# Reworked tail of the FFN: last down-projection step, final norm and output store split by token tile

A Trainium2 kernel in raw Bass, reviewed for correctness before it was run.

## The reference

~~~python
import math
import jax, jax.numpy as jnp
from jax import lax
import numpy as np
D_MODEL = 2048
BATCH = 1
SEQ = 256
DEPTH = 1
RET_HEADS = 8
RET_DK = 128
RET_DV = 256
RET_CHUNK = 128
ROPE_BASE = 10000.0
MOBA_HEADS = 16
MOBA_HD = 128
MOBA_BLOCK = 256
MOBA_TOPK = 3
MOBA_Q_CHUNK = 64
D_FF = 5632
CONV_WIDTH = 3
NORM_EPS = 1e-6
GN_EPS = 1e-5
RET_QK_W = RET_HEADS * RET_DK
RET_V_W = RET_HEADS * RET_DV
MOBA_W = MOBA_HEADS * MOBA_HD
IN_SPLITS = (RET_QK_W, RET_QK_W, RET_V_W, RET_V_W, MOBA_W, MOBA_W, MOBA_W, D_MODEL, D_MODEL)
IN_WIDTH = sum(IN_SPLITS)
IN_OFFSETS = [int(o) for o in np.cumsum(IN_SPLITS)[:-1]]
kernel_name = "hybrid_retention_moba_convffn_block"
def rms_norm(x, w):
    xf = x.astype(jnp.float32)
    y = xf * lax.rsqrt(jnp.mean(xf * xf, axis=-1, keepdims=True) + NORM_EPS)
    return (y * w.astype(jnp.float32)).astype(x.dtype)
def rotary(x, pos):
    half = x.shape[-1] // 2
    inv = ROPE_BASE ** (-jnp.arange(half, dtype=jnp.float32) / half)
    ang = pos.astype(jnp.float32)[:, None] * inv[None, :]
    cos = jnp.cos(ang)[None, :, None, :]
    sin = jnp.sin(ang)[None, :, None, :]
    x1, x2 = x[..., :half], x[..., half:]
    return jnp.concatenate([x1 * cos - x2 * sin, x1 * sin + x2 * cos], axis=-1)
def retention(q, k, v):
    B, S, H, dk = q.shape
    dv = v.shape[-1]
    C = RET_CHUNK
    N = S // C
    f32 = jnp.float32
    log_g = jnp.log1p(-jnp.exp2(-5.0 - jnp.arange(H, dtype=f32)))
    q = q.astype(f32).reshape(B, N, C, H, dk)
    k = (k.astype(f32) * (dk ** -0.5)).reshape(B, N, C, H, dk)
    v = v.astype(f32).reshape(B, N, C, H, dv)
    idx = jnp.arange(C)
    diff = idx[:, None] - idx[None, :]
    dec = jnp.where(diff[None] >= 0,
                    jnp.exp(jnp.maximum(diff, 0).astype(f32)[None] * log_g[:, None, None]), 0.0)
    s = jnp.einsum('bnihd,bnjhd->bnhij', q, k) * dec[None, None]
    inner = jnp.einsum('bnhij,bnjhe->bnihe', s, v)
    zeta = jnp.exp((C - 1 - idx).astype(f32)[None, :] * log_g[:, None])
    kv = jnp.einsum('bnjhd,bnjhe->bnhde', k * zeta.T[None, None, :, :, None], v)
    g_chunk = jnp.exp(C * log_g)[None, :, None, None]
    def step(R, kv_n):
        return R * g_chunk + kv_n, R
    _, R_prev = lax.scan(step, jnp.zeros((B, H, dk, dv), f32), jnp.moveaxis(kv, 1, 0))
    R_prev = jnp.moveaxis(R_prev, 0, 1)
    xi = jnp.exp((idx + 1).astype(f32)[None, :] * log_g[:, None])
    cross = jnp.einsum('bnihd,bnhde->bnihe', q * xi.T[None, None, :, :, None], R_prev)
    return (inner + cross).reshape(B, S, H, dv)
def group_norm_heads(o):
    mu = jnp.mean(o, axis=-1, keepdims=True)
    var = jnp.mean(jnp.square(o - mu), axis=-1, keepdims=True)
    return (o - mu) * lax.rsqrt(var + GN_EPS)
def moba_attention(q, k, v):
    B, S, H, hd = q.shape
    dtype = q.dtype
    nb = -(-S // MOBA_BLOCK)
    pad = nb * MOBA_BLOCK - S
    kp = jnp.pad(k, ((0, 0), (0, pad), (0, 0), (0, 0))).reshape(B, nb, MOBA_BLOCK, H, hd)
    vp = jnp.pad(v, ((0, 0), (0, pad), (0, 0), (0, 0))).reshape(B, nb, MOBA_BLOCK, H, hd)
    k_mean = jnp.mean(kp.astype(jnp.float32), axis=2)
    kbh = jnp.transpose(kp, (0, 3, 1, 2, 4))
    vbh = jnp.transpose(vp, (0, 3, 1, 2, 4))
    n_sel = min(MOBA_TOPK, nb - 1)
    scale = 1.0 / math.sqrt(hd)
    QC = MOBA_Q_CHUNK
    nq = S // QC
    qc = jnp.moveaxis(q.reshape(B, nq, QC, H, hd), 1, 0)
    b_ix = jnp.arange(B)[:, None, None, None]
    h_ix = jnp.arange(H)[None, :, None, None]
    def step(args):
        qi, ci = args
        q_pos = ci * QC + jnp.arange(QC)
        qblk = (ci * QC) // MOBA_BLOCK
        k_own = lax.dynamic_index_in_dim(kp, qblk, axis=1, keepdims=False)
        v_own = lax.dynamic_index_in_dim(vp, qblk, axis=1, keepdims=False)
        k_pos = qblk * MOBA_BLOCK + jnp.arange(MOBA_BLOCK)
        s_own = jnp.einsum('bqhd,bkhd->bhqk', qi, k_own).astype(jnp.float32) * scale
        s_own = jnp.where((k_pos[None, :] <= q_pos[:, None])[None, None], s_own, -jnp.inf)
        if n_sel > 0:
            gate = jnp.einsum('bqhd,bnhd->bhqn', qi.astype(jnp.float32), k_mean)
            gate = jnp.where((jnp.arange(nb) < qblk)[None, None, None], gate, -jnp.inf)
            _, sel = lax.top_k(gate, n_sel)
            valid = sel < qblk
            k_sel = kbh[b_ix, h_ix, sel]
            v_sel = vbh[b_ix, h_ix, sel]
            s_sel = jnp.einsum('bqhd,bhqskd->bhqsk', qi, k_sel).astype(jnp.float32) * scale
            s_sel = jnp.where(valid[..., None], s_sel, -jnp.inf).reshape(B, H, QC, n_sel * MOBA_BLOCK)
            p = jax.nn.softmax(jnp.concatenate([s_own, s_sel], axis=-1), axis=-1).astype(dtype)
            p_own = p[..., :MOBA_BLOCK]
            p_sel = p[..., MOBA_BLOCK:].reshape(B, H, QC, n_sel, MOBA_BLOCK)
            o = (jnp.einsum('bhqk,bkhd->bqhd', p_own, v_own)
                 + jnp.einsum('bhqsk,bhqskd->bqhd', p_sel, v_sel))
        else:
            p_own = jax.nn.softmax(s_own, axis=-1).astype(dtype)
            o = jnp.einsum('bhqk,bkhd->bqhd', p_own, v_own)
        return o
    out = lax.map(step, (qc, jnp.arange(nq)))
    return jnp.moveaxis(out, 0, 1).reshape(B, S, H, hd)
def token_mixer(u, w_in, ret_w_o, moba_w_o, w_out):
    B, S, _ = u.shape
    dtype = u.dtype
    proj = u @ w_in
    rq, rk, rv, rg, mq, mk, mv, ga, gb = jnp.split(proj, IN_OFFSETS, axis=-1)
    pos = jnp.arange(S)
    rq = rotary(rq.astype(jnp.float32).reshape(B, S, RET_HEADS, RET_DK), pos)
    rk = rotary(rk.astype(jnp.float32).reshape(B, S, RET_HEADS, RET_DK), pos)
    o_ret = group_norm_heads(retention(rq, rk, rv.reshape(B, S, RET_HEADS, RET_DV)))
    o_ret = (jax.nn.silu(rg.astype(jnp.float32)) * o_ret.reshape(B, S, RET_V_W)).astype(dtype)
    y_ret = o_ret @ ret_w_o
    o_moba = moba_attention(mq.reshape(B, S, MOBA_HEADS, MOBA_HD),
                            mk.reshape(B, S, MOBA_HEADS, MOBA_HD),
                            mv.reshape(B, S, MOBA_HEADS, MOBA_HD))
    y_moba = o_moba.reshape(B, S, MOBA_W) @ moba_w_o
    merged = jax.nn.sigmoid(ga) * y_ret + jax.nn.sigmoid(gb) * y_moba
    return merged @ w_out
def conv_ffn(u, w_up, conv_w, conv_b, w_down):
    S = u.shape[1]
    h = u @ w_up
    hp = jnp.pad(h, ((0, 0), (CONV_WIDTH - 1, 0), (0, 0)))
    h = sum(hp[:, i:i + S] * conv_w[i] for i in range(CONV_WIDTH)) + conv_b
    a, b = jnp.split(h, 2, axis=-1)
    return (jax.nn.silu(a) * b) @ w_down
def setup_inputs(seed: int = 0) -> dict:
    key = jax.random.key(seed)
    ks = jax.random.split(key, 18)
    f32 = jnp.float32
    L, D = DEPTH, D_MODEL
    def nrm(k, shape, scale):
        return jax.random.normal(k, shape, f32) * scale
    return {
        "x": nrm(ks[0], (BATCH, SEQ, D), 1.0),
        "c": nrm(ks[1], (BATCH, D), 1.0),
        "ada_w": nrm(ks[2], (L, D, 6 * D), 0.01),
        "ada_b": nrm(ks[3], (L, 6 * D), 0.01),
        "mix_norm_pre": 1.0 + nrm(ks[4], (L, D), 0.05),
        "mix_norm_post": 1.0 + nrm(ks[5], (L, D), 0.05),
        "w_in": nrm(ks[6], (L, D, IN_WIDTH), D ** -0.5),
        "ret_w_o": nrm(ks[7], (L, RET_V_W, D), RET_V_W ** -0.5),
        "moba_w_o": nrm(ks[8], (L, MOBA_W, D), MOBA_W ** -0.5),
        "w_out": nrm(ks[9], (L, D, D), D ** -0.5),
        "ffn_norm_pre": 1.0 + nrm(ks[10], (L, D), 0.05),
        "ffn_norm_post": 1.0 + nrm(ks[11], (L, D), 0.05),
        "ffn_w_up": nrm(ks[12], (L, D, 2 * D_FF), D ** -0.5),
        "ffn_conv_w": nrm(ks[13], (L, CONV_WIDTH, 2 * D_FF), CONV_WIDTH ** -0.5),
        "ffn_conv_b": nrm(ks[14], (L, 2 * D_FF), 0.01),
        "ffn_w_down": nrm(ks[15], (L, D_FF, D), D_FF ** -0.5),
    }
def reference(x, c, ada_w, ada_b, mix_norm_pre, mix_norm_post, w_in, ret_w_o, moba_w_o, w_out,
              ffn_norm_pre, ffn_norm_post, ffn_w_up, ffn_conv_w, ffn_conv_b, ffn_w_down):
    c_act = jax.nn.silu(c)
    for l in range(DEPTH):
        mod = c_act @ ada_w[l] + ada_b[l]
        sh1, sc1, g1, sh2, sc2, g2 = [m[:, None, :] for m in jnp.split(mod, 6, axis=-1)]
        u = rms_norm(x, mix_norm_pre[l]) * (1.0 + sc1) + sh1
        y = token_mixer(u, w_in[l], ret_w_o[l], moba_w_o[l], w_out[l])
        x = x + (1.0 + g1) * rms_norm(y, mix_norm_post[l])
        u = rms_norm(x, ffn_norm_pre[l]) * (1.0 + sc2) + sh2
        y = conv_ffn(u, ffn_w_up[l], ffn_conv_w[l], ffn_conv_b[l], ffn_w_down[l])
        x = x + (1.0 + g2) * rms_norm(y, ffn_norm_post[l])
    return x
_drawn_inputs = setup_inputs
def setup_inputs(seed=0):
    import zlib
    import numpy as np
    out = dict(_drawn_inputs(seed))
    spreads = {}
    factors = {'ffn_conv_b': 7.379}
    for name, (base, spread) in spreads.items():
        noise = np.random.default_rng([zlib.crc32(name.encode()), seed]).standard_normal(out[name].shape)
        drawn = base * np.exp(spread * noise) if base else spread * noise
        out[name] = __import__('jax').numpy.asarray(drawn.astype(out[name].dtype))
    for name, factor in factors.items():
        out[name] = (out[name] * factor).astype(out[name].dtype)
    return out
~~~

## The kernel before

This version passed the check below.

Parts that the change does not touch are left out, as marked.

~~~python
import math
from contextlib import ExitStack
import numpy as np
import concourse.bass as bass
from concourse import mybir
F32 = mybir.dt.float32
F32R = mybir.dt.float32r
ALU = mybir.AluOpType
ACT = mybir.ActivationFunctionType
AX = mybir.AxisListType
P = 128
SEQ, D = 256, 2048
T = SEQ // P
KT = D // P
RET_HEADS, RET_DK, RET_DV = 8, 128, 256
MOBA_HEADS, MOBA_HD = 16, 128
D_FF = 5632
NORM_EPS, GN_EPS = 1e-6, 1e-5
ROPE_BASE = 10000.0
NC = 512
KB = 4
HB = 8
SETH = 4
COL_RQ, COL_RK, COL_RV, COL_RG, COL_MQ, COL_MK, COL_MV, COL_GA, COL_GB = (
    0, 1024, 2048, 4096, 6144, 8192, 10240, 12288, 14336)
RET_SETS = RET_HEADS // SETH
MOBA_SETS = MOBA_HEADS // SETH
G_FIRST = 3
FIRST_COLS = (COL_RV, COL_RQ, COL_RK)
FIRST_BANKS = (2, 0, 4)
G_MOBA = 6 * RET_SETS
G_GA = G_MOBA + 4 * MOBA_SETS
G_RETO = G_GA + 4
G_MOBAO = G_RETO + 4
G_OUT = G_MOBAO + 4
G_UP = G_OUT + 4
UPS = D_FF // (2 * P)
G_DOWN = G_UP + UPS
DOWNS = D_FF // (KB * P)
ADA_BG = 256
ADA_CHUNKS = 4 * D // ADA_BG
MASKED = -1.7e38
def hybrid_block(nc, x, c, ada_w, ada_b, mix_norm_pre, mix_norm_post, w_in, ret_w_o, moba_w_o, w_out,
# ... lines 44 to 46 left out
    def sb(name, shape, dt=F32, stack=ctx):
        return stack.enter_context(nc.sbuf_tensor(name, shape, dt))
    def sem(name):
        return ctx.enter_context(nc.semaphore(name))
# ... lines 51 to 59 left out
    with ctx:
# ... lines 61 to 143 left out
        ps = ctx.enter_context(nc.psum_tensor("ps", [P, 8, NC], F32))
# ... lines 145 to 215 left out
        gain_col = sem("gain_col")
        gain_diag = sem("gain_diag")
        gain_spread = sem("gain_spread")
        gain_ready = sem("gain_ready")
        x_back = sem("x_back")
        y_squared = sem("y_squared")
        y_gained = sem("y_gained")
        x2_ready = sem("x2_ready")
        x2_squared = sem("x2_squared")
        rstd_diag = sem("rstd_diag")
        x2_turned = sem("x2_turned")
        x2_normed = sem("x2_normed")
        row_spread = sem("row_spread")
        row_ready = sem("row_ready")
        u2_ready = sem("u2_ready")
        mod2 = sem("mod2")
        pad_set = sem("pad_set")
        up_low = sem("up_low")
        up_sum = sem("up_sum")
        conv_step = sem("conv_step")
        a_ready = sem("a_ready")
        g_ready = sem("g_ready")
        g_high = sem("g_high")
        g_split = sem("g_split")
        y2_squared = sem("y2_squared")
        y2_gained = sem("y2_gained")
        out_ready = sem("out_ready")
        stored = sem("stored")
        block = ctx.enter_context(nc.Block())
        diag_rstd, rstd_row = gT[:, 42, :], gT[:, 43, :]
        vectors = (c[0], mix_norm_pre[0], ffn_norm_pre[0], ada_b[0, 0:D], ada_b[0, D:2 * D], ada_b[0, 3 * D:4 * D],
                   ada_b[0, 4 * D:5 * D])
        def wait(engine, semaphore, value):
            if not isinstance(value, int) or value > 0:
                engine.wait_ge(semaphore, value)
        def moba_out_of_psum(s, g):
            return ((mqk_nat, 4 * s + 2), (mqk_nat, 4 * s + 4), (mv_ready, 2 * s + 2), (gate_ready, 2 * s + 2))[g]
        def out_of_psum(G):
            if G < 0:
                return None
            if G < G_MOBA:
                s, g = divmod(G, 6)
                if G == 1:
                    return rv_ready, 2
                if G == 2:
                    return rot_ready, 2
                return ((rot_ready, 4 * s + 2), (rot_ready, 4 * s + 4), (rv_ready, 4 * s + 2),
                        (rv_ready, 4 * s + 4), (rg_ready, 2 * s + 1), (rg_ready, 2 * s + 2))[g]
            if G < G_GA:
# ... lines 265 to 271 left out
        def _(sp):
            for n in range(4):
                sp.dma_start(rows[n * KT:(n + 1) * KT, :], vectors[n].rearrange("(k p) -> k p", p=P)).then_inc(rows_in, 16)
            def first_chunk(kb, which, n):
                for b in range(4):
                    wait(sp, ada1_step, KT * (n - 1) + KB * (b + 1))
                    sp.dma_start(ada_first[:, b, :, :], w_tile(ada_w, b, kb * NC + which * D)).then_inc(ada1_in[b], 16)
            for kb in range(KT // KB):
                first_chunk(kb, 0, 2 * kb)
                if kb == 0:
                    for t in range(T):
                        sp.dma_start(x_sb[:, t, :], x[0, t * P:(t + 1) * P, :]).then_inc(x_in[t], 16)
                for g, col in enumerate(FIRST_COLS):
                    if g == 1:
                        first_chunk(kb, 1, 2 * kb + 1)
                    m_ = G_FIRST * kb + g
                    wait(sp, split_ready, 2 * (m_ - 4) + 2)
                    sp.dma_start(stage[:, m_ % 4, :, :], w_tile(w_in, kb, col)).then_inc(loaded[m_ % 4], 16)
            def load(w, G, col):
                for b in range(4):
                    sp.wait_ge(split_ready, 8 * G - 8 + 2 * b + 2)
                    sp.dma_start(stage[:, b, :, :], w_tile(w, b, col)).then_inc(loaded[b], 16)
            for s in range(RET_SETS):
                for g, col in enumerate((COL_RQ + s * NC, COL_RK + s * NC, COL_RV + s * 2 * NC,
                                         COL_RV + s * 2 * NC + NC, COL_RG + s * 2 * NC, COL_RG + s * 2 * NC + NC)):
                    if 6 * s + g >= G_FIRST:
                        load(w_in, 6 * s + g, col)
            with sp.Fori(0, MOBA_SETS) as s:
                for g, col in enumerate((COL_MQ, COL_MK, COL_MV, COL_GB)):
                    load(w_in, G_MOBA + 4 * s + g, col + s * NC)
            for w, G0, col in ((w_in, G_GA, COL_GA), (ret_w_o, G_RETO, 0), (moba_w_o, G_MOBAO, 0), (w_out, G_OUT, 0)):
                with sp.Fori(0, 4) as n:
                    load(w, G0 + n, col + n * NC)
            up = ffn_w_up[0].rearrange("(k p) (c n) -> p k c n", p=P, c=2)
            with sp.Fori(0, UPS) as j:
                for b in range(4):
                    sp.wait_ge(split_ready, 8 * (G_UP + j) - 8 + 2 * b + 2)
                    for half in range(2):
                        sp.dma_start(stage[:, b, :, half * 2 * P:(half + 1) * 2 * P],
                                     up[:, b * KB:(b + 1) * KB, half, bass.ds(j * 2 * P, 2 * P)]).then_inc(loaded[b], 16)
            down = ffn_w_down[0].rearrange("(k p) n -> p k n", p=P)
            with sp.Fori(0, DOWNS) as kb:
                for n in range(4):
                    sp.wait_ge(split_ready, 8 * (G_DOWN + kb) - 8 + 2 * n + 2)
                    sp.dma_start(stage[:, n, :, :],
                                 down[:, bass.ds(kb * KB, KB), n * NC:(n + 1) * NC]).then_inc(loaded[n], 16)
            for t in range(T):
                for n in range(4):
                    sp.wait_ge(out_ready, 4 * t + n + 1)
                    sp.dma_start(out[0, t * P:(t + 1) * P, n * NC:(n + 1) * NC],
                                 y_gain[:, t, n * NC:(n + 1) * NC]).then_inc(stored, 16)
            sp.wait_ge(stored, 16 * 4 * T)
        @block.gpsimd
        def _(pool):
            pool.memset(ones[:, :], 1.0).then_inc(ones_set, 1)
            for n, src in enumerate((mix_norm_post[0], ffn_norm_post[0], ada_b[0, 2 * D:3 * D], ada_b[0, 5 * D:6 * D])):
                pool.dma_start(post_rows[n * KT:(n + 1) * KT, :],
                              src.rearrange("(k p) -> k p", p=P)).then_inc(post_rows_in, 16)
            for n in range(3):
                pool.dma_start(conv_rows[:, n, :], ffn_conv_w[0, n].rearrange("(k p) -> k p", p=P)).then_inc(post_rows_in, 16)
            pool.dma_start(conv_rows[:, 3, :], ffn_conv_b[0].rearrange("(k p) -> k p", p=P)).then_inc(post_rows_in, 16)
            bg = ada_w[0].rearrange("(k p) n -> p k n", p=P)
            def chunk(j):
                for q in range(4):
                    if isinstance(j, int) and 4 * j + q == 0:
                        pool.wait_ge(ada1_cols, 8)
                    elif not isinstance(j, int) or 4 * j + q > 1:
                        pool.wait_ge(ada_step, 16 * j + 4 * q - 4)
                    pool.dma_start(ada_ring[:, q % 2, :, :],
                                   bg[:, q * KB:(q + 1) * KB, bass.ds(j * ADA_BG + 2 * D, ADA_BG)]
                                   ).then_inc(ada_in[q % 2], 16)
            chunk(0)
            with pool.Fori(1, ADA_CHUNKS) as j:
                chunk(j)
        @block.tensor
        def _(pe):
            def multiply(kt, bank, slot, k):
                for t in range(T):
                    acc = ps[:, bank + t, :]
# ... lines 351 to 356 left out
            def product(G, parity, out_before=None, lhs_phase=None, side=None):
                for h in range(HB):
                    if h == 0 and out_before is not None:
                        pe.wait_ge(*out_before)
                    if lhs_phase is not None:
                        pe.wait_ge(lhs_ready, 8 * lhs_phase + h + 1)
                    pe.wait_ge(split_ready, 8 * G + h + 1)
                    for k in range(2):
                        last = multiply(2 * h + k, 2 * parity, h % 4, k)
                    last.then_inc(used, 1)
                    if side is not None:
                        side(h)
# ... lines 369 to 383 left out
            def turn_x():
                pe.wait_ge(x_scaled, 2)
                for pair in range(KT // 2):
                    wait(pe, xT_ready, pair - 3)
                    turn(pair % 4, [x_sb[:, t, (2 * pair + k) * P:(2 * pair + k + 1) * P]
                                    for k in range(2) for t in range(T)]).then_inc(x_turned, 1)
            pe.wait_ge(ones_set, 1)
            def sum_first(n, which):
                wait(pe, ada1_cols, n - 1)
                pe.wait_ge(ada1_step, KT * (n + 1))
                for i in range(4):
# ... lines 395 to 398 left out
            def grow_first(kb):
                for g in range(G_FIRST):
                    for half in range(2):
                        n = 2 * (G_FIRST * kb + g) + half
                        pe.wait_ge(lhs_ready, 2 * kb + half + 1)
                        pe.wait_ge(split_ready, n + 1)
                        if n == 4:
                            pe.wait_ge(cols_ready, 4)
                        for k in range(2):
                            kt = KB * kb + 2 * half + k
                            last = multiply(kt, FIRST_BANKS[g], n % 4, k)
                        last.then_inc(used, 1)
                        if (g, half) == (2, 0) and kb + 1 < KT // KB:
                            sum_first(2 * kb + 2, 0)
# ... lines 413 to 570 left out
            pe.wait_ge(merge_kept, 4)
            pe.wait_ge(gain_ready, 4)
            for pair in range(3):
                turn_x2(pair)
            pe.wait_ge(rstd_diag, 2)
            pe.matmul(ps[:, 7, 0:SEQ], ones[:, :], diag_rstd, start=True, stop=True).then_inc(row_spread, 1)
            turn_x2(3)
            def up_product(j, parity, first):
                G = G_UP + j
                for h in range(HB):
                    if h == 0:
                        if first and parity == 0:
                            pe.wait_ge(y_gained, 8)
                        elif first:
                            pe.wait_ge(gain_ready, 5)
                        else:
                            pe.wait_ge(up_sum, j - 1)
                    if first and parity == 0:
                        pe.wait_ge(lhs_ready, 8 * 4 + h + 1)
                    pe.wait_ge(split_ready, 8 * G + h + 1)
                    for k in range(2):
                        kt = 2 * h + k
                        for ct in range(4):
                            pe.matmul(ps[:, 4 * parity + ct, :], w_high[:, h % 4, k, ct * P:(ct + 1) * P], lhs[:, kt, :],
                                      start=kt == 0, stop=False)
                            last = pe.matmul(ps[:, 4 * parity + ct, 0:SEQ], w_low[:, h % 4, k, ct * P:(ct + 1) * P],
                                             lhs[:, kt, 0:SEQ], start=False, stop=kt == KT - 1)
                    last.then_inc(used, 1)
                    if first and parity == 0 and h < 4:
                        turn_x2(4 + h)
# ... lines 601 to 611 left out
            def down_step(kb, parity, first=False, final=False):
                G = G_DOWN + kb
                for h in range(HB):
                    n = h // 2
                    if h < 2:
                        pe.wait_ge(g_split, 2 * kb + h + 1)
                    if first and h == 0:
                        pe.wait_ge(up_sum, UPS - 1)
                    if first and h == 4:
                        pe.wait_ge(up_sum, UPS)
                    pe.wait_ge(split_ready, 8 * G + h + 1)
                    for k in range(2):
                        kk = 2 * (h % 2) + k
                        for t in range(T):
                            acc = ps[:, 2 * n + t, :]
                            hi = g_lhs[:, parity, kk, t * P:(t + 1) * P]
                            lo = g_lhs[:, parity, kk, SEQ + t * P:SEQ + (t + 1) * P]
                            pe.matmul(acc, hi, w_high[:, h % 4, k, :], start=first and kk == 0, stop=False)
                            pe.matmul(acc, hi, w_low[:, h % 4, k, :], start=False, stop=False)
                            last = pe.matmul(acc, lo, w_high[:, h % 4, k, :], start=False, stop=final and kk == 3)
                    last.then_inc(used, 1)
            down_step(0, 0, first=True)
            with pe.Fori(0, (DOWNS - 3) // 2) as i:
                down_step(2 * i + 1, 1)
                down_step(2 * i + 2, 0)
            down_step(DOWNS - 2, 1)
            down_step(DOWNS - 1, 0, final=True)
        @block.scalar
        def _(act):
            def high_part(n, slot, h, load_count):
                if h % 2 == 0:
                    act.wait_ge(loaded[slot], load_count)
                wait(act, used, n - 3)
                act.activation(w_high[:, h % 4, :, :], stage[:, slot, 2 * (h % 2):2 * (h % 2) + 2, :],
                               ACT.Copy).then_inc(high_ready, 1)
            def group(G, side=None, loads=None):
                for h in range(HB):
                    high_part(8 * G + h, h // 2, h, 16 * (G + 1 if loads is None else loads))
                    if side is not None:
                        side(h)
            def lhs_pair(phase, i, src, G_before):
                wait(act, used, 8 * G_before + i + 1)
                act.activation(lhs[:, 2 * i:2 * i + 2, 0:SEQ], src[:, 2 * i:2 * i + 2, :], ACT.Copy
                               ).then_inc(lhs_high, 1)
            def load_root_table():
                act.wait_ge(ones_set, 1)
                act.activation(spare_root[:, :], ones[:, 0:1], ACT.Sqrt).then_inc(root_loaded, 1)
            def root_of_norm(k):
                act.wait_ge(norm_mean, k + 1)
                act.activation(rstd[:, :], rstd[:, :], ACT.Sqrt).then_inc(norm_root, 1)
            act.dma_start(ident[:, :], identity[:, :]).then_inc(ident_in, 16)
            for n in range(4, 7):
                act.dma_start(rows[n * KT:(n + 1) * KT, :], vectors[n].rearrange("(k p) -> k p", p=P)).then_inc(rows_in, 16)
            act.wait_ge(cols_turned, 1)
            act.activation(c_act[:, :], ps[:, 4, 0:KT], ACT.Silu).then_inc(cols_ready, 1)
            act.activation(cols[:, :], ps[:, 4, 0:7 * KT], ACT.Copy).then_inc(cols_ready, 1)
            junk = src_b[:, 0:8, :].rearrange("p k n -> p (k n)")
            for t in range(T):
                act.wait_ge(x_in[t], 16)
                if t:
                    act.wait_ge(squared, t)
                act.activation(junk, x_sb[:, t, :], ACT.Square, accum_out=squares[:, t, 0:1]).then_inc(squared, 1)
            root_of_norm(0)
            act.wait_ge(norm_inv, 1)
            for t in range(T):
                act.activation(x_sb[:, t, :], x_sb[:, t, :], ACT.Copy, scale=rstd[:, t:t + 1]).then_inc(x_scaled, 1)
            for i in range(KT // 2):
                act.wait_ge(x_turned, i + 1)
                act.activation(src_a[:, 2 * i:2 * i + 2, :], ps[:, i % 4, :].rearrange("p (k n) -> p k n", k=2),
                               ACT.Copy).then_inc(xT_ready, 1)
            act.wait_ge(cols_turned, 2)
            act.activation(post_cols[:, :], ps[:, 5, 352:352 + 4 * KT], ACT.Copy).then_inc(cols_ready, 1)
            act.activation(conv_cols[:, :, :], ps[:, 5, 0:352].rearrange("p (n k) -> p n k", n=4), ACT.Copy
                           ).then_inc(cols_ready, 1)
            def keep_v(n, done, bank):
                act.wait_ge(used, done)
                wait(act, ret_summed, n // 2 * 2)
                for t in range(T):
                    act.activation(v_ret[:, t, n % 2 * NC:(n % 2 + 1) * NC], ps[:, bank + t, :], ACT.Copy
# ... lines 691 to 703 left out
            def ret_side(G):
                def side(h):
                    for s in range(RET_SETS):
                        g = G - 6 * s
                        if (g, h) in ((3, 7), (4, 2)):
                            n = 2 * s + g - 3
                            act.wait_ge(rqk_turned, n + 1)
                            wait(act, ret_scored, s)
                            act.activation((qT_ret, kT_ret)[g - 3][:, :, :],
                                           ps[:, 4:6, :].rearrange("p b (h n) -> p (b h) n", h=2),
                                           ACT.Copy).then_inc(rqk_ready, 1)
                        if h == 3 and g in (3, 4) and G > G_FIRST:
                            keep_v(2 * s + g - 3, 8 * G, 2 * ((G - 1) % 2))
                        if (g, h) in ((5, 0), (5, 5)):
                            n = 2 * s + h // 5
                            act.wait_ge(gn_var, n + 1)
                            act.activation(inv_std[:, :], inv_std[:, :], ACT.Sqrt).then_inc(gn_root, 1)
                        if h == 3 and g in (5, 6):
                            n = 2 * s + g - 5
                            act.wait_ge(used, 8 * G)
                            wait(act, ret_gated, n)
                            act.activation(gate_r[:, :, :], ps[:, 2 * ((G - 1) % 2):2 * ((G - 1) % 2) + 2, :],
                                           ACT.Silu).then_inc(rg_ready, 1)
# ... lines 727 to 744 left out
            def moba_set(s, first):
                def side_of(g):
                    ret = ret_side(G_MOBA) if first and g == 0 else None
                    G = G_MOBA + 4 * s + g
# ... lines 749 to 808 left out
            for G in range(G_GA, G_UP):
                phase, n = divmod(G - G_GA, 4)
                def side(h):
# ... lines 812 to 824 left out
                    if G_MOBAO < G <= G_OUT and h == 5:
                        k = G - 1 - G_MOBAO
                        act.wait_ge(merge_turned, k + 1)
                        act.activation(src_a[:, 4 * k:4 * k + 4, :], ps[:, 4:6, :].rearrange("p b (k n) -> p (b k) n", k=2),
                                       ACT.Copy).then_inc(merge_kept, 1)
                    if G_MOBAO < G <= G_OUT and h == 0:
                        k = G - 1 - G_MOBAO
                        act.wait_ge(gain_spread, k + 1)
                        act.activation(gain_b[:, k * NC:(k + 1) * NC], ps[:, 6, :], ACT.Copy).then_inc(gain_ready, 1)
                    if G == G_OUT and h == 5:
                        act.wait_ge(gated, 8 + 12)
                        for t in range(T):
                            act.dma_start(x_sb[:, t, :], x[0, t * P:(t + 1) * P, :]).then_inc(x_back, 16)
                    if G > G_OUT and h == 3:
                        square_y(G - 1 - G_OUT, (G - 1) % 2)
# ... lines 840 to 842 left out
            def up_side(j, par_before):
                def side(h):
                    if h == 3:
                        act.wait_ge(used, 8 * (G_UP + j))
                        wait(act, up_sum, j - 1)
                        act.activation(h_low[:, :, :], ps[:, 4 * par_before:4 * par_before + 4, SEQ:2 * SEQ],
                                       ACT.Copy).then_inc(up_low, 1)
                    if h == 7:
                        act.wait_ge(conv_step, 12 * j)
                        wait(act, g_ready, j - 1)
                        act.activation(a_act[:, :, :], h_conv[:, 0:2, :], ACT.Silu).then_inc(a_ready, 1)
                return side
            def first_up_side(h):
                if h == 2:
# ... lines 857 to 859 left out
                    for i in range(2 * T):
                        n, t = divmod(i, 2)
                        act.wait_ge(x2_ready, i + 1)
                        wait(act, x2_squared, i)
                        act.activation(spare[:, 0:D // 2], x_sb[:, t, n * D // 2:(n + 1) * D // 2], ACT.Square,
                                       accum_out=squares[:, t, n:n + 1]).then_inc(x2_squared, 1)
                    root_of_norm(2)
                    act.wait_ge(row_spread, 1)
                    act.activation(rstd_row, ps[:, 7, 0:SEQ], ACT.Copy).then_inc(row_ready, 1)
                    act.wait_ge(mod2, 3)
                if h >= 2:
# ... lines 871 to 877 left out
            def second_up_side(h):
                if h == 0:
                    act.wait_ge(gain_spread, 5)
                    act.activation(gain_b[:, :].rearrange("p (b n) -> p b n", b=4), ps[:, 4:8, :], ACT.Copy
                                   ).then_inc(gain_ready, 1)
                up_side(1, 0)(h)
            def up_loads(j):
# ... lines 885 to 889 left out
                group(G_UP + 2 * i + 1, up_side(2 * i + 1, 0), up_loads(2 * i + 1))
            def g_part(kb, i, parity):
                act.wait_ge(g_ready, 2 * kb + i + 1)
                wait(act, used, 8 * (G_DOWN + kb - 1))
                act.activation(g_lhs[:, parity, 2 * i:2 * i + 2, 0:SEQ], gT[:, bass.ds(KB * kb + 2 * i, 2), :], ACT.Copy
                               ).then_inc(g_high, 1)
            def down_side(kb, parity, first=False):
                def side(h):
                    if first and h < 2:
                        g_part(0, h, 0)
                    if first:
                        up_side(UPS, 1)(h)
                    if h in (4, 5):
                        g_part(kb + 1, h - 4, 1 - parity)
                return side
            def down_loads(kb):
                return G_DOWN + UPS + kb + 1
            group(G_DOWN, down_side(0, 0, True), down_loads(0))
            with act.Fori(0, (DOWNS - 3) // 2) as i:
                group(G_DOWN + 2 * i + 1, down_side(2 * i + 1, 1), down_loads(2 * i + 1))
                group(G_DOWN + 2 * i + 2, down_side(2 * i + 2, 0), down_loads(2 * i + 2))
            group(G_DOWN + DOWNS - 2, down_side(DOWNS - 2, 1), down_loads(DOWNS - 2))
            act.wait_ge(root_loaded, 1)
            load_root_table()
            group(G_DOWN + DOWNS - 1, None, down_loads(DOWNS - 1))
            for n in range(4):
                act.wait_ge(used, 8 * (G_DOWN + DOWNS - 1) + 2 * n + 2)
                for t in range(T):
                    wait(act, y2_squared, 2 * n + t)
                    if n == 3 and t == 1:
                        act.wait_ge(y2_gained, 7)
                    act.activation(gT[:, 0:2, :].rearrange("p k n -> p (k n)"), ps[:, 2 * n + t, :], ACT.Square,
                                   accum_out=squares[:, t, n:n + 1]
                                   ).then_inc(y2_squared, 1)
            root_of_norm(3)
        @block.vector
        def _(dve):
            def low_part(n, slot, h):
                dve.wait_ge(high_ready, n + 1)
                dve.tensor_tensor(w_low[:, h % 4, :, :], stage[:, slot, 2 * (h % 2):2 * (h % 2) + 2, :],
                                  w_high[:, h % 4, :, :].bitcast(F32), ALU.subtract).then_inc(split_ready, 1)
            def group(G, side=None, ada=None):
                for h in range(HB):
                    if ada is not None:
                        ada_step_of(*ada, 2 * h)
                    low_part(8 * G + h, h // 2, h)
                    if ada is not None:
                        ada_step_of(*ada, 2 * h + 1)
                    if side is not None:
                        side(h)
            def ada_step_of(j, parity, i):
                b = i // KB
                if i % KB == 0:
                    dve.wait_ge(ada_in[b % 2], 16 * (2 * j + b // 2 + 1))
                block_, acc = ada_ring[:, b % 2, i % KB, :], ada_acc[:, parity, :]
                if i == 0:
                    if not (isinstance(j, int) and j < 2):
                        dve.wait_ge(ada_summed, j - 1)
                    op = dve.tensor_scalar(acc, block_, c_act[:, 0:1], None, ALU.mult)
# ... lines 949 to 956 left out
            def lhs_pair(phase, i, src):
                dve.wait_ge(lhs_high, 8 * phase + i + 1)
                dve.tensor_tensor(lhs[:, 2 * i:2 * i + 2, SEQ:2 * SEQ], src[:, 2 * i:2 * i + 2, :],
                                  lhs[:, 2 * i:2 * i + 2, 0:SEQ].bitcast(F32), ALU.subtract).then_inc(lhs_ready, 1)
            def mean_of(k, parts):
                src = squares[:, :, 0]
                if parts > 1:
                    dve.tensor_reduce(mean_sq[:, :], squares[:, :, 0:parts], AX.X, ALU.add).then_inc(norm_sum, 1)
                    dve.wait_ge(norm_sum, k)
                    src = mean_sq[:, :]
                dve.tensor_scalar(rstd[:, :], src, 1.0 / D, NORM_EPS, ALU.mult, ALU.add).then_inc(norm_mean, 1)
            def inverse_root(k):
                dve.wait_ge(norm_root, k + 1)
                dve.reciprocal(rstd[:, :], rstd[:, :]).then_inc(norm_inv, 1)
            def rstd_of(k, parts):
                mean_of(k, parts)
                inverse_root(k)
                dve.wait_ge(norm_inv, k + 1)
            dve.wait_ge(cols_ready, 2)
            def first_chunk(kb, which, n, between):
                for i in range(KT):
# ... lines 978 to 980 left out
                    if i < 2:
                        wait(dve, ada1_summed, n - 1)
                        op = dve.tensor_scalar(acc, block_, c_act[:, i:i + 1], None, ALU.mult)
                    else:
# ... lines 985 to 1240 left out
            def up_side(j, par_before):
                def side(h):
                    if h == 3:
                        dve.wait_ge(up_low, j)
                        wait(dve, conv_step, 12 * (j - 1))
                        dve.tensor_tensor(h_pad[:, :, 2:2 + SEQ], ps[:, 4 * par_before:4 * par_before + 4, 0:SEQ],
                                          h_low[:, :, :], ALU.add).then_inc(up_sum, 1)
                    if h in (4, 5, 6):
                        if h == 4:
                            dve.wait_ge(up_sum, j)
                            wait(dve, g_ready, j - 1)
                            if isinstance(j, int) and j == 1:
                                dve.wait_ge(pad_set, 1)
                        for c in range(4):
                            tile = 2 * (j - 1) + c % 2 + (c // 2) * (D_FF // P)
                            acc = h_conv[:, c, :]
                            if h > 4:
                                dve.wait_ge(conv_step, 12 * (j - 1) + 4 * (h - 5) + c + 1)
                            conv(acc, c, tile, h - 4, None if h == 4 else acc).then_inc(conv_step, 1)
                    if h == 7:
                        dve.wait_ge(a_ready, j)
# ... lines 1262 to 1268 left out
            def first_up_side(h):
                if h == 2:
# ... lines 1271 to 1275 left out
                    for n in range(2):
                        for t in range(T):
                            half = slice(n * D // 2, (n + 1) * D // 2)
                            dve.scalar_tensor_tensor(out=x_sb[:, t, half], in0=y_gain[:, t, half], scalar=rstd[:, t:t + 1],
                                                     in1=x_sb[:, t, half], op0=ALU.mult, op1=ALU.add).then_inc(x2_ready, 1)
                    dve.wait_ge(x2_squared, 4)
                    rstd_of(2, 2)
# ... lines 1283 to 1301 left out
                up_side(1, 0)(h)
            group(G_UP, first_up_side)
            group(G_UP + 1, second_up_side)
            with dve.Fori(1, UPS // 2) as i:
                group(G_UP + 2 * i, up_side(2 * i, 1))
                group(G_UP + 2 * i + 1, up_side(2 * i + 1, 0))
            def g_part(kb, i, parity):
                dve.wait_ge(g_high, 2 * kb + i + 1)
                dve.tensor_tensor(g_lhs[:, parity, 2 * i:2 * i + 2, SEQ:2 * SEQ], gT[:, bass.ds(KB * kb + 2 * i, 2), :],
                                  g_lhs[:, parity, 2 * i:2 * i + 2, 0:SEQ].bitcast(F32), ALU.subtract).then_inc(g_split, 1)
            def down_side(kb, parity, first=False):
                def side(h):
                    if first and h < 2:
                        g_part(0, h, 0)
                    if first:
                        up_side(UPS, 1)(h)
                    if h in (4, 5):
                        g_part(kb + 1, h - 4, 1 - parity)
                return side
            group(G_DOWN, down_side(0, 0, True))
            with dve.Fori(0, (DOWNS - 3) // 2) as i:
                group(G_DOWN + 2 * i + 1, down_side(2 * i + 1, 1))
                group(G_DOWN + 2 * i + 2, down_side(2 * i + 2, 0))
            group(G_DOWN + DOWNS - 2, down_side(DOWNS - 2, 1))
            group(G_DOWN + DOWNS - 1)
            dve.wait_ge(g_ready, UPS)
            for n in range(4):
                dve.wait_ge(used, 8 * (G_DOWN + DOWNS - 1) + 2 * n + 2)
                if n == 0:
                    dve.wait_ge(gain_ready, 5)
                for t in range(T) if n < 3 else (1, 0):
                    if n < 3 or t == 0:
                        dve.wait_ge(y2_squared, 2 * n + t + 1)
                    dve.tensor_tensor(y_gain[:, t, n * NC:(n + 1) * NC], ps[:, 2 * n + t, :],
                                      gain_b[:, n * NC:(n + 1) * NC], ALU.mult).then_inc(y2_gained, 1)
            dve.wait_ge(y2_squared, 8)
            rstd_of(3, 4)
            dve.wait_ge(y2_gained, 8)
            for t in range(T):
                for n in range(4):
                    o = y_gain[:, t, n * NC:(n + 1) * NC]
                    dve.scalar_tensor_tensor(out=o, in0=o, scalar=rstd[:, t:t + 1], in1=x_sb[:, t, n * NC:(n + 1) * NC],
                                             op0=ALU.mult, op1=ALU.add).then_inc(out_ready, 1)
def kernel(**inputs):
    import concourse.bacc as bacc
    from concourse.bass_utils import run_bass_kernel_spmd
    names = ["x", "c", "ada_w", "ada_b", "mix_norm_pre", "mix_norm_post", "w_in", "ret_w_o", "moba_w_o", "w_out",
             "ffn_norm_pre", "ffn_norm_post", "ffn_w_up", "ffn_conv_w", "ffn_conv_b", "ffn_w_down"]
    half = RET_DK // 2
    angle = (np.arange(SEQ, dtype=np.float32)[:, None]
             * (ROPE_BASE ** (-np.arange(half, dtype=np.float32) / half)).astype(np.float32)[None, :])
    by_tile = lambda a: np.ascontiguousarray(a.reshape(T, P, P).transpose(1, 0, 2)).astype(np.float32)
    cos, sin = np.cos(angle), np.sin(angle)
    diff = np.arange(SEQ)[None, :] - np.arange(P)[:, None]
    log_g = np.log1p(-np.exp2(-5.0 - np.arange(RET_HEADS)))
    decay = np.where(diff[:, None, :] >= 0, np.exp(np.maximum(diff, 0)[:, None, :] * log_g[None, :, None]), 0.0)
    tri = np.where(np.arange(P)[None, :] <= np.arange(P)[:, None], 0.0, MASKED)
    tables = {
        "identity": np.eye(P, dtype=np.float32),
        "rope_cos": by_tile(np.concatenate([cos, cos], axis=1)),
        "rope_sin": by_tile(np.concatenate([-sin, sin], axis=1)),
        "causal": np.concatenate([tri, np.zeros((P, P)), tri], axis=1).astype(np.float32),
        "decay": (decay * RET_DK ** -0.5).astype(np.float32),
    }
    nc = bacc.Bacc("TRN2", target_bir_lowering=False, num_devices=1)
    arrays, args = {}, []
# ... lines 1368 to 1370 left out
    for name, a in arrays.items():
        args.append(nc.dram_tensor(name, a.shape, mybir.dt.from_np(a.dtype), kind="ExternalInput").ap())
    args.append(nc.dram_tensor("out", (1, SEQ, D), F32, kind="ExternalOutput").ap())
# ... lines 1374 to 1377 left out
~~~

## The change

The last down-projection step is reordered so that the four output banks of token tile 0 finish before those of tile 1. Squares, gain, mean, root, residual add and store can then run for tile 0 while the tensor engine is still finishing tile 1. A new semaphore, `y2_done`, announces each finished bank, and per-tile semaphores carry the short norm chain between the scalar and vector engines. The output leaves in four half-row stores instead of eight quarter-row stores.

~~~diff
--- before.py
+++ after.py
@@ -236,8 +236,13 @@
         a_ready = sem("a_ready")
         g_ready = sem("g_ready")
         g_high = sem("g_high")
         g_split = sem("g_split")
+        y2_done = sem("y2_done")
+        y2_summed = sem("y2_summed")
+        y2_mean = sem("y2_mean")
+        y2_root = sem("y2_root")
+        y2_inv = sem("y2_inv")
         y2_squared = sem("y2_squared")
         y2_gained = sem("y2_gained")
         out_ready = sem("out_ready")
         stored = sem("stored")
@@ -315,13 +320,13 @@
                     sp.wait_ge(split_ready, 8 * (G_DOWN + kb) - 8 + 2 * n + 2)
                     sp.dma_start(stage[:, n, :, :],
                                  down[:, bass.ds(kb * KB, KB), n * NC:(n + 1) * NC]).then_inc(loaded[n], 16)
             for t in range(T):
-                for n in range(4):
-                    sp.wait_ge(out_ready, 4 * t + n + 1)
-                    sp.dma_start(out[0, t * P:(t + 1) * P, n * NC:(n + 1) * NC],
-                                 y_gain[:, t, n * NC:(n + 1) * NC]).then_inc(stored, 16)
-            sp.wait_ge(stored, 16 * 4 * T)
+                for half in range(2):
+                    sp.wait_ge(out_ready, 2 * t + half + 1)
+                    sp.dma_start(out[0, t * P:(t + 1) * P, half * D // 2:(half + 1) * D // 2],
+                                 y_gain[:, t, half * D // 2:(half + 1) * D // 2]).then_inc(stored, 16)
+            sp.wait_ge(stored, 16 * 2 * T)
         @block.gpsimd
         def _(pool):
             pool.memset(ones[:, :], 1.0).then_inc(ones_set, 1)
             for n, src in enumerate((mix_norm_post[0], ffn_norm_post[0], ada_b[0, 2 * D:3 * D], ada_b[0, 5 * D:6 * D])):
@@ -634,9 +639,31 @@
             with pe.Fori(0, (DOWNS - 3) // 2) as i:
                 down_step(2 * i + 1, 1)
                 down_step(2 * i + 2, 0)
             down_step(DOWNS - 2, 1)
-            down_step(DOWNS - 1, 0, final=True)
+            def last_part(n, t, slot, half, stop):
+                for k in range(2):
+                    kk = 2 * half + k
+                    acc = ps[:, 2 * n + t, :]
+                    hi = g_lhs[:, 0, kk, t * P:(t + 1) * P]
+                    lo = g_lhs[:, 0, kk, SEQ + t * P:SEQ + (t + 1) * P]
+                    pe.matmul(acc, hi, w_high[:, slot, k, :], start=False, stop=False)
+                    pe.matmul(acc, hi, w_low[:, slot, k, :], start=False, stop=False)
+                    last = pe.matmul(acc, lo, w_high[:, slot, k, :], start=False, stop=stop and k == 1)
+                return last
+            for n in range(4):
+                if n == 0:
+                    pe.wait_ge(g_split, 2 * (DOWNS - 1) + 1)
+                pe.wait_ge(split_ready, 8 * (G_DOWN + DOWNS - 1) + n + 1)
+                for t in range(T):
+                    last = last_part(n, t, n, 0, False)
+                last.then_inc(used, 1)
+            pe.wait_ge(g_split, 2 * (DOWNS - 1) + 2)
+            for t in range(T):
+                for n in range(4):
+                    if t == 0:
+                        pe.wait_ge(split_ready, 8 * (G_DOWN + DOWNS - 1) + 4 + n + 1)
+                    last_part(n, t, n, 1, True).then_inc(y2_done, 1)
         @block.scalar
         def _(act):
             def high_part(n, slot, h, load_count):
                 if h % 2 == 0:
@@ -910,19 +937,26 @@
                 group(G_DOWN + 2 * i + 2, down_side(2 * i + 2, 0), down_loads(2 * i + 2))
             group(G_DOWN + DOWNS - 2, down_side(DOWNS - 2, 1), down_loads(DOWNS - 2))
             act.wait_ge(root_loaded, 1)
             load_root_table()
-            group(G_DOWN + DOWNS - 1, None, down_loads(DOWNS - 1))
-            for n in range(4):
-                act.wait_ge(used, 8 * (G_DOWN + DOWNS - 1) + 2 * n + 2)
-                for t in range(T):
-                    wait(act, y2_squared, 2 * n + t)
-                    if n == 3 and t == 1:
-                        act.wait_ge(y2_gained, 7)
+            G_LAST = G_DOWN + DOWNS - 1
+            for half in range(2):
+                for n in range(4):
+                    i = 8 * G_LAST + 4 * half + n
+                    if half == 0:
+                        act.wait_ge(loaded[n], 16 * down_loads(DOWNS - 1))
+                    act.wait_ge(used, i - 3)
+                    act.activation(w_high[:, n, :, :], stage[:, n, 2 * half:2 * half + 2, :], ACT.Copy
+                                   ).then_inc(high_ready, 1)
+            for t in range(T):
+                for n in range(4):
+                    i = 4 * t + n
+                    act.wait_ge(y2_done, i + 1)
+                    wait(act, y2_squared, i)
                     act.activation(gT[:, 0:2, :].rearrange("p k n -> p (k n)"), ps[:, 2 * n + t, :], ACT.Square,
-                                   accum_out=squares[:, t, n:n + 1]
-                                   ).then_inc(y2_squared, 1)
-            root_of_norm(3)
+                                   accum_out=squares[:, t, n:n + 1]).then_inc(y2_squared, 1)
+                act.wait_ge(y2_mean, t + 1)
+                act.activation(rstd[:, t:t + 1], rstd[:, t:t + 1], ACT.Sqrt).then_inc(y2_root, 1)
         @block.vector
         def _(dve):
             def low_part(n, slot, h):
                 dve.wait_ge(high_ready, n + 1)
@@ -1322,26 +1356,35 @@
             with dve.Fori(0, (DOWNS - 3) // 2) as i:
                 group(G_DOWN + 2 * i + 1, down_side(2 * i + 1, 1))
                 group(G_DOWN + 2 * i + 2, down_side(2 * i + 2, 0))
             group(G_DOWN + DOWNS - 2, down_side(DOWNS - 2, 1))
-            group(G_DOWN + DOWNS - 1)
+            G_LAST = G_DOWN + DOWNS - 1
+            for half in range(2):
+                for n in range(4):
+                    dve.wait_ge(high_ready, 8 * G_LAST + 4 * half + n + 1)
+                    dve.tensor_tensor(w_low[:, n, :, :], stage[:, n, 2 * half:2 * half + 2, :],
+                                      w_high[:, n, :, :].bitcast(F32), ALU.subtract).then_inc(split_ready, 1)
             dve.wait_ge(g_ready, UPS)
-            for n in range(4):
-                dve.wait_ge(used, 8 * (G_DOWN + DOWNS - 1) + 2 * n + 2)
-                if n == 0:
-                    dve.wait_ge(gain_ready, 5)
-                for t in range(T) if n < 3 else (1, 0):
-                    if n < 3 or t == 0:
-                        dve.wait_ge(y2_squared, 2 * n + t + 1)
+            dve.wait_ge(gain_ready, 5)
+            for t in range(T):
+                for n in range(4):
+                    i = 4 * t + n
+                    dve.wait_ge(y2_done, i + 1)
                     dve.tensor_tensor(y_gain[:, t, n * NC:(n + 1) * NC], ps[:, 2 * n + t, :],
                                       gain_b[:, n * NC:(n + 1) * NC], ALU.mult).then_inc(y2_gained, 1)
-            dve.wait_ge(y2_squared, 8)
-            rstd_of(3, 4)
-            dve.wait_ge(y2_gained, 8)
-            for t in range(T):
-                for n in range(4):
-                    o = y_gain[:, t, n * NC:(n + 1) * NC]
-                    dve.scalar_tensor_tensor(out=o, in0=o, scalar=rstd[:, t:t + 1], in1=x_sb[:, t, n * NC:(n + 1) * NC],
+                dve.wait_ge(y2_squared, 4 * t + 4)
+                dve.tensor_reduce(mean_sq[:, t:t + 1], squares[:, t, :], AX.X, ALU.add).then_inc(y2_summed, 1)
+                dve.wait_ge(y2_summed, t + 1)
+                dve.tensor_scalar(rstd[:, t:t + 1], mean_sq[:, t:t + 1], 1.0 / D, NORM_EPS, ALU.mult, ALU.add
+                                  ).then_inc(y2_mean, 1)
+                dve.wait_ge(y2_root, t + 1)
+                dve.reciprocal(rstd[:, t:t + 1], rstd[:, t:t + 1]).then_inc(y2_inv, 1)
+                dve.wait_ge(y2_inv, t + 1)
+                dve.wait_ge(y2_gained, 4 * t + 4)
+                for half in range(2):
+                    o = y_gain[:, t, half * D // 2:(half + 1) * D // 2]
+                    dve.scalar_tensor_tensor(out=o, in0=o, scalar=rstd[:, t:t + 1],
+                                             in1=x_sb[:, t, half * D // 2:(half + 1) * D // 2],
                                              op0=ALU.mult, op1=ALU.add).then_inc(out_ready, 1)
 def kernel(**inputs):
     import concourse.bacc as bacc
     from concourse.bass_utils import run_bass_kernel_spmd
~~~

## The check

The check is the build for the chip, then a run in the instruction-level simulator with its race detector on. The run must end, and the outputs must be finite and agree with the reference within bounds. The ways it can end:

A. it passes
B. a data race: two accesses to the same memory (SBUF, PSUM or DRAM) that nothing orders, a PSUM bank conflict among them
C. a semaphore race: a wait that different increments can meet, or an increment or clear that is not ordered with a wait and can change what the wait sees
D. deadlock or hang: instructions wait on each other for ever, whether the build finds the cycle, the simulator stops, or the run times out
E. NaN or inf turns up in an output or on the way
F. wrong values: finite, but they differ from the reference by more than the check allows
G. a read of memory that was never written or still holds another tile's data, or an access out of bounds
H. the build refuses the kernel: no space, an operand or instruction that the hardware rules do not allow, or a check of the builder such as low-precision accumulation
I. the chip stops the program with an error

## The review, before the run

**PSUM banks in the new tail (greatest risk).** After `last_part(n, t, n, 1, True).then_inc(y2_done, 1)`, bank `2n+t` has two readers.
- The scalar engine does `act.wait_ge(y2_done, i + 1)` and squares `ps[:, 2 * n + t, :]`.
- The vector engine does `dve.wait_ge(y2_done, i + 1)` and multiplies the same `ps[:, 2 * n + t, :]` by `gain_b`.

At i = 0 both wait for `y2_done` 1 and both open bank 0 across all 128 partitions. Scalar's other wait, `wait(act, y2_squared, i)`, concerns only its own earlier squares. Vector's next wait on scalar is `dve.wait_ge(y2_squared, 4 * t + 4)`, which comes after all four multiplies of the tile. Nothing orders the two reads in either direction.

The same holds for i = 1 to 7. At banks 0, 2, 4 and 6 the tensor engine paces both readers, so they tend to start together. Each read covers 512 fp32 columns and takes more than half a microsecond, so the overlap is real and not only formal.

That both accesses are reads does not excuse them. The Trainium skill's "PSUM — Partial Sum Buffer" page says two engines in one bank and quadrant at once collide, scalar read against vector read included.

The old tail kept them apart. Vector waited `y2_squared, 2 * n + t + 1` before each multiply for n < 3. At n = 3 it took t in the order (1, 0), and scalar waited `y2_gained, 7` before bank 7. The multiply needs no data from the square, so those waits served bank exclusion. The change removes all of them.

**Tensor against the readers: safe.** In the second pass tile 0 writes banks 0, 2, 4, 6 and tile 1 writes 1, 3, 5, 7. Each bank is read only after its own `y2_done`, and no bank is written again.

**`w_high` / `w_low` reuse: safe.** With i = 8·G_LAST + 4·half + n, scalar waits `used, i - 3`.
- For half 0, n = 0 that is 8G−3, the count after the previous step's h = 4, the last user of slot 0.
- For half 1 it is 8G+n+1, which is the `used` increment after both t of first-half part n.
- Vector follows `high_ready`, so it inherits this order.

**Weight contents: safe.** `stage[:, n, 2 * half:2 * half + 2, :]` matches the old slot `h // 2` and its half. `kk = 2 * half + k` picks the matching `g_lhs` rows. DOWNS = 11, so step 10 uses parity 0, as before.

**Counts: safe.**
- `split_ready` gains 8: first-half waits are 8G+n+1 and second-half waits are 8G+4+n+1.
- `used` gains only 4 in this step, and no remaining wait asks for more.
- `g_split` waits reach 2·10+2 = 22, produced by the step before.
- `y2_done` and `y2_squared` reach 8.
- `out_ready` reaches 4, and `stored` reaches 64 = 16·2·T.

**Deadlock: none found.** Tile 0's chain is squares, `y2_mean` 1, `y2_root` 1, `y2_inv` 1. Scalar begins tile 1 after its root, and the tensor engine waits for none of this.

**SBUF ordering: safe.**
- The junk output in `gT[:, 0:2, :]` is written after `y2_done`, which follows the last `g_split` and so vector's last read of `gT`.
- `rstd[:, t:t+1]` passes through `y2_mean`, `y2_root` and `y2_inv`.
- `mean_sq` has its `y2_summed` wait.
- `y_gain` is complete before the in-place residual add because of `y2_gained, 4 * t + 4`.
- Each store follows `out_ready` and touches a different half from later writes.

**Shapes and numerics: safe.** The old code reduced `squares[:, :, 0:4]`. The new `squares[:, t, :]` gives the same sum if the tile is four wide; its allocation is not shown. Accumulation starts in step 0, and each bank gets one stop flag. The root table is loaded before the tail.

The least trusted place is the pair of unordered reads of `ps[:, 2 * n + t, :]`, first at bank 0.

A 8%, B 85%, C 1%, D 2%, E 0.5%, F 1%, G 1%, H 1%, I 0.5%.

Forecast: B.

## The result

The version failed with a data race.

~~~text
PsumBankConflict: PSUM bank conflict (core 0): Activation READ(ps) and the earlier DVE READ(ps) both use PSUM bank 0, partitions 0-31, and nothing orders them: the earlier instruction is DVE instruction #1942 and engine Activation is only synchronized with DVE instructions through #1938. Two engines may not access one 2048-byte PSUM bank within the same 32-partition quadrant at the same time, reads included and whether or not their bytes overlap (here partitions 0-127 on DVE and 0-127 on Activation): the bank is one single-ported RAM per partition and the hardware does not arbitrate. On trn2 the NEFF runs to completion and NRT reports TRAINIUM_NC_ERROR_TYPE_PSUM_COLLISION (NRT_EXEC_COMPLETED_WITH_ERR, code 1004), a colliding read can return corrupted data and a colliding Activation or DVE write is mostly dropped; measured for every pairing of a PE write, an Activation read or write and a DVE read or write in one block, clean across quadrants and across banks. Order the two with a semaphore wait, or put them on different banks. (neuron-cc's scheduler fences such pairs, in a pass concourse does not run; Tile serializes the accesses to each PSUM bank.)
Prior Instruction I-11312 : DVE TensorTensor wait:S[y2_done]>=1 out=[dt.float32@y_gain_set:[[4096, 128], [1, 512]]] in=[dt.float32@ps_set:[[4096, 128], [1, 512]], dt.float32@gain_b_set:[[2048, 128], [1, 512]]] op=AluOpType.mult  update:S[y2_gained]++1
Current Instruction I-8040 : ACT Activation wait:S[y2_done]>=1 out=[dt.float32@gT_set:[[11264, 128], [1, 512]], dt.float32@squares_set:[[8, 128], [1, 1]]] in=[dt.float32@ps_set:[[4096, 128], [1, 512]], 0, 1, 0] func=ActivationFunctionType.Square  update:S[y2_squared]++1
~~~

## The repair

A later version passed the same check. Against the failing version:

~~~diff
--- before.py
+++ after.py
@@ -1359,29 +1359,31 @@
             group(G_DOWN + DOWNS - 2, down_side(DOWNS - 2, 1))
             G_LAST = G_DOWN + DOWNS - 1
             for half in range(2):
                 for n in range(4):
                     dve.wait_ge(high_ready, 8 * G_LAST + 4 * half + n + 1)
                     dve.tensor_tensor(w_low[:, n, :, :], stage[:, n, 2 * half:2 * half + 2, :],
                                       w_high[:, n, :, :].bitcast(F32), ALU.subtract).then_inc(split_ready, 1)
             dve.wait_ge(g_ready, UPS)
             dve.wait_ge(gain_ready, 5)
+            def y2_gain(t, n):
+                dve.wait_ge(y2_squared, 4 * t + n + 1)
+                dve.tensor_tensor(y_gain[:, t, n * NC:(n + 1) * NC], ps[:, 2 * n + t, :],
+                                  gain_b[:, n * NC:(n + 1) * NC], ALU.mult).then_inc(y2_gained, 1)
             for t in range(T):
-                for n in range(4):
-                    i = 4 * t + n
-                    dve.wait_ge(y2_done, i + 1)
-                    dve.tensor_tensor(y_gain[:, t, n * NC:(n + 1) * NC], ps[:, 2 * n + t, :],
-                                      gain_b[:, n * NC:(n + 1) * NC], ALU.mult).then_inc(y2_gained, 1)
+                for n in range(3):
+                    y2_gain(t, n)
                 dve.wait_ge(y2_squared, 4 * t + 4)
                 dve.tensor_reduce(mean_sq[:, t:t + 1], squares[:, t, :], AX.X, ALU.add).then_inc(y2_summed, 1)
                 dve.wait_ge(y2_summed, t + 1)
                 dve.tensor_scalar(rstd[:, t:t + 1], mean_sq[:, t:t + 1], 1.0 / D, NORM_EPS, ALU.mult, ALU.add
                                   ).then_inc(y2_mean, 1)
+                y2_gain(t, 3)
                 dve.wait_ge(y2_root, t + 1)
                 dve.reciprocal(rstd[:, t:t + 1], rstd[:, t:t + 1]).then_inc(y2_inv, 1)
                 dve.wait_ge(y2_inv, t + 1)
                 dve.wait_ge(y2_gained, 4 * t + 4)
                 for half in range(2):
                     o = y_gain[:, t, half * D // 2:(half + 1) * D // 2]
                     dve.scalar_tensor_tensor(out=o, in0=o, scalar=rstd[:, t:t + 1],
                                              in1=x_sb[:, t, half * D // 2:(half + 1) * D // 2],
                                              op0=ALU.mult, op1=ALU.add).then_inc(out_ready, 1)
~~~

## Which parts matter

Each of these was run through the same check:

- only the part of the repair at lines 1368 to 1373 (from `for t in range(T):`) of the failing version: deadlocked ("DeadlockException: Deadlock detected! / simulate(): machine quiescent with 14 timeline(s) still parked — deadlock: /   core 0 I-11325: parked on SemWait { wait: SyncWait { sync_type: semaphore, id: 209, ant_name: Some("y2_gained"), wait_mode: sem_ge_imm, wait_value: Some(4), wait_reg: None }, receive_overhead_ns: 7 }")

## Why

**The fault.** In the failing version, both engines that read a finished down-projection bank are released by the same event, and neither waits for the other's read of that bank before its own.
- The scalar engine does `act.wait_ge(y2_done, i + 1)` and squares `ps[:, 2 * n + t, :]`.
- The vector engine does `dve.wait_ge(y2_done, i + 1)` and multiplies the same `ps[:, 2 * n + t, :]` by `gain_b`.

With i = 4·t + n, the value `y2_done` >= 1 belongs to i = 0, so t = 0, n = 0 and the bank is 0. The tool names exactly this pair: a DVE TensorTensor and an ACT Activation with Square, both waiting on `S[y2_done]>=1`, both reading bank 0 over partitions 0-127.

The other waits do not help. Scalar's `wait(act, y2_squared, i)` follows only its own squares. Vector's `dve.wait_ge(y2_squared, 4 * t + 4)` stands after all four multiplies of the tile. The `y2_mean` and `y2_root` waits of a tile also stand after both engines' reads of that tile.

**The tool's numbers.** Scalar learns of vector's progress through the tensor engine. The matmuls that raise `y2_done` to 1 waited for `split_ready` at 8·(G_DOWN + DOWNS - 1) + 5, which is vector's subtract for half 1, n = 0. After it come three more subtracts (n = 1, 2, 3) and then the multiply. If standalone waits take no instruction number, these are #1938, then #1939 to #1941, then #1942. That agrees with "only synchronized with DVE instructions through #1938".

The same pairing recurs for i = 1 to 7. The tool stopped at the first.

**What removes it.** The curing line is the first one in `y2_gain`: `dve.wait_ge(y2_squared, 4 * t + n + 1)`, which replaces the wait on `y2_done`. Scalar raises `y2_squared` to that value when its square of the same bank completes, so vector's read comes strictly after scalar's.

Dropping the `y2_done` wait on vector loses nothing. The square itself waited for `y2_done` at i + 1, so the matmul still precedes the multiply. When scalar moves on to the next i it opens another bank. This is a cure: the two accesses are really separated in time.

**What only rearranges.** Moving the n = 3 multiply behind the `tensor_scalar` that raises `y2_mean` is not needed for bank order, because the wait inside `y2_gain`, which is `y2_squared` at 4·t + 4 for n = 3, orders that multiply after the square in either position. It lets scalar start the root without first waiting for that multiply. But once the loop is cut to `range(3)`, the later call `y2_gain(t, 3)` is required for the count.

**The partial run.** Lines 1368 to 1373 alone bring in `y2_gain` and the loop over three banks, without the later call. In code order vector then has three multiplies, the reduce, the mean, the reciprocal, and `dve.wait_ge(y2_gained, 4 * t + 4)`, which asks for 4 at t = 0. Only three increments stand before that wait. The next one in that part is tile 1's first multiply, which stands behind the wait in the same queue. Vector therefore waits for itself, which is the printed park on `y2_gained` with value 4. The printed text of that run shows a deadlock and no bank conflict.

**A smaller repair (not run).** Keep the loop over four banks and replace `dve.wait_ge(y2_done, i + 1)` with `dve.wait_ge(y2_squared, i + 1)`.

**Not settled.** No run shows whether the two reads overlap in real time, or at which banks.

## On a chip

Yes, wherever the two reads overlap: the Trainium skill's "PSUM — Partial Sum Buffer" page reports that a ScalarE read against a VectorE read in one bank and quadrant raised the collision on every measured execute, ended with status 1004 and mostly returned wrong data. Here that could corrupt the squares or the gained output. Whether this kernel's timing makes them overlap was not run.

## The review in hindsight

The review forecast B and named the exact pair. The deciding step was to take the two `y2_done` waits at i = 0, check scalar's other wait and vector's next wait on scalar, and conclude "Nothing orders the two reads in either direction." It then refused to excuse the pair because both are reads, and it compared the old tail's `y2_squared` and `y2_gained` waits, which the change had removed.

One supporting claim is weaker than it sounds: "At banks 0, 2, 4 and 6 the tensor engine paces both readers, so they tend to start together." At bank 0 the latest vector instruction the matmuls wait for is the half-1, n = 0 subtract, while vector's queue still holds three subtracts before its multiply. Vector may therefore reach bank 0 well after scalar. The conclusion that "the overlap is real and not only formal" was not established by the code. The forecast did not need it, since the missing order was enough for the checker.

## What to carry to other kernels

When a tail is reordered so that a new "bank finished" semaphore releases several consumers, list every engine that opens each PSUM bank and, for each pair of accesses, find the wait that puts one after the other's completion, reads against reads included. A wait that carries no data may be the only thing keeping two engines off one bank, so account for each wait that a change deletes. When an increment is moved out of a loop, count the increments that stand before each wait in the same queue: the partial repair supplied three where four were asked for, and deadlocked.
